# A change to a kernel

A Trainium2 kernel in raw Bass for eight cores. Each change is traced through the code before it is run; then its result is given, and at the end why.

## The inputs

From the reference program:

~~~python
D_MODEL = 1024
BATCH = 4
SEQ = 4096
DEPTH = 1
N_MEM = 256
CONV_WIDTH = D_MODEL
CONV_K = 3
POOL_WINDOWS = (2, 4, 8, 16)
POOL_GROUPS = len(POOL_WINDOWS)
POOL_WIDTH = D_MODEL
POOL_GROUP_DIM = POOL_WIDTH // POOL_GROUPS
X_HEADS = 4
X_HEAD_DIM = D_MODEL // X_HEADS
X_WIDTH = X_HEADS * X_HEAD_DIM
N_BRANCH = 3
D_FF = ((8 * D_MODEL // 3 + 255) // 256) * 256
EPS = 1e-6
IN_SPLITS = (CONV_WIDTH, CONV_WIDTH, CONV_WIDTH, POOL_WIDTH, X_WIDTH, D_MODEL, D_MODEL, D_MODEL)
D_IN = sum(IN_SPLITS)
kernel_name = "hybrid_gated_conv_pool_memxattn_block"
def setup_inputs(seed: int = 0) -> dict:
    key = jax.random.key(seed)
    ks = jax.random.split(key, 20)
    f32 = jnp.float32
    L = DEPTH
    def nrm(k, shape, fan_in):
        return jax.random.normal(k, shape, f32) * (fan_in ** -0.5)
    def gain(k, shape):
        return 1.0 + 0.05 * jax.random.normal(k, shape, f32)
    return {
        "x": jax.random.normal(ks[0], (BATCH, SEQ, D_MODEL), f32),
        "mem": jax.random.normal(ks[1], (BATCH, N_MEM, D_MODEL), f32),
        "norm_mix": gain(ks[2], (L, D_MODEL)),
        "w_in": nrm(ks[3], (L, D_MODEL, D_IN), D_MODEL),
        "conv_w": nrm(ks[4], (L, CONV_K, CONV_WIDTH), CONV_K),
        "w_conv_out": nrm(ks[5], (L, CONV_WIDTH, D_MODEL), CONV_WIDTH),
        "w_pool": nrm(ks[6], (L, POOL_GROUPS, POOL_GROUP_DIM, POOL_GROUP_DIM), POOL_GROUP_DIM),
        "pool_scale": gain(ks[7], (L, POOL_WIDTH)),
        "norm_mem": gain(ks[8], (L, D_MODEL)),
        "w_kv": nrm(ks[9], (L, D_MODEL, 2 * X_WIDTH), D_MODEL),
        "w_xattn_out": nrm(ks[10], (L, X_WIDTH, D_MODEL), X_WIDTH),
        "w_out": nrm(ks[11], (L, D_MODEL, D_MODEL), D_MODEL),
        "norm_ffn": gain(ks[12], (L, D_MODEL)),
        "w_gate": nrm(ks[13], (L, D_MODEL, D_FF), D_MODEL),
        "w_up": nrm(ks[14], (L, D_MODEL, D_FF), D_MODEL),
        "w_down": nrm(ks[15], (L, D_FF, D_MODEL), D_FF),
        "norm_final": gain(ks[16], (D_MODEL,)),
    }
~~~

## The kernel

This version passes the check below. Parts that the changes do not touch are left out, as marked.

~~~python
import numpy as np
import concourse.bass as bass
import concourse.mybir as mybir
from concourse.bass_utils import run_bass_kernel_spmd
F32 = mybir.dt.float32
BF16 = mybir.dt.bfloat16
AF = mybir.ActivationFunctionType
ALU = mybir.AluOpType
AX = mybir.AxisListType
P = 128
D = 1024
KC = 8
# ... lines 13 to 19 stand in the diff
DIN = 8192
DFF = 2816
NF = DFF // P
NMEM = 256
SW = 2048
RING = 12
# ... lines 26 to 34 stand in the diff
    def __init__(self, nc, known):
        self.nc, self.known = nc, known
        self.handles, self.count, self.over = {}, {}, {}
    def handle(self, sem):
        if sem not in self.handles:
            self.handles[sem] = self.nc.alloc_semaphore(sem)
        return self.handles[sem]
    def done(self, sem, *steps, by=1):
        self.count[sem] = self.count.get(sem, 0) + by
        for s in steps:
            assert s not in self.over, s
            self.over[s] = (sem, self.count[sem])
        return self.handle(sem), by
    def dma(self, sem, *steps):
        return self.done(sem, *steps, by=16)
    def at(self, *step):
        sem, value = self.known["over"][step] if self.known else ("counting", 1)
        return self.handle(sem), value
class Engine:
    def __init__(self, engine):
        self.engine, self.passed = engine, {}
    def wait_ge(self, sem, value):
        if self.passed.get(sem.name, 0) < value:
            self.passed[sem.name] = value
            self.engine.wait_ge(sem, value)
class Banks:
    def __init__(self):
        self.next, self.base, self.old, self.holder = 0, {}, {}, {}
    def turn(self, n):
        b = self.next
        while b + n > 8:
            b = 0
        self.next = (b + n) % 8
        return b
    def take(self, product, n):
        return self.put(product, self.turn(n), n)
    def put(self, product, b, n):
        self.base[product] = b
        self.old[product] = {self.holder[b + i] for i in range(n) if b + i in self.holder}
        self.holder.update((b + i, product) for i in range(n))
        return b
def ring_places():
    place, before, holder = {}, {}, {}
    turn, kept = 0, set()
# ... lines 79 to 87 left out
    def conv(hf, g):
        new(*[("in", hf, o, g) for o in (C_A, U_A, B_A)])
# ... lines 90 to 114 left out
    kept.update(place[("td", n)] for n in range(4))
    new(*[("gu", 0, c) for c in range(9, NF)])
    new(*[("as", n) for n in AS])
    new(*[("gu", 1, c) for c in range(NF)])
# ... lines 119 to 125 stand in the diff
W_DOWN = ((0, 2, 22), (11, 2, 40), (3, 2, 24), (14, 2, 42), (7, 2, 32), (18, 2, 36), (9, 2, 34), (20, 2, 38),
          (5, 2, 26), (16, 2, 28), (2, 1, 30), (13, 1, 31))
W_DOWN_AT = {k + i: a + i for k, n, a in W_DOWN for i in range(n)}
W_DOWN_C = (3, 4, 5, 6, 7, 9, 8, 10, 11, 12, 13, 13)
W_DOWN_FREED = (None, None, None, None, 0, 2, 1, 3, 4, 6, 7, 7)
D_GROUPS = ((0, 2), (3, 2), (7, 2), (9, 2), (5, 2), (2, 1))
# ... lines 132 to 138 stand in the diff
STAT.update({("mem", mt): 9 + mt for mt in range(2)})
STAT.update({("b", i): 11 + i for i in range(NT)})
# ... lines 141 to 144 left out
HB_TURN = {user: n for n, user in enumerate(HB_USERS)}
TMP_OF = {("y", 0, i): t for i, t in enumerate((5, 1, 6, 4, 0, 5, 1, 6))}
TMP_OF.update({("y", 1, i): t for i, t in enumerate((5, 4, 0, 1, 6, 5, 4, 0))})
PLACE, BEFORE = ring_places()
BANKS_C = ((2, 0, 4), (4, 2, 0), (0, 4, 2), (2, 0, 4), (0, 2, 4), (2, 4, 0), (4, 0, 2), (0, 2, 4))
BANKS_M = tuple(((2, 4, 0), (4, 0, 2), (0, 2, 4))[j % 3] for j in range(8))
ROLES = ((0, 1, 5, 4, 6), (0, 4, 5, 1, 6))
def emit(nc, known):
    steps = Steps(nc, known)
    done, dma, at = steps.done, steps.dma, steps.at
    banks = Banks()
    def din(name, shape):
        return nc.dram_tensor(name, list(shape), F32, kind="ExternalInput")
    x_d = din("x", (HALO + 2 * TM, D))
    mem_d = din("mem", (NMEM, D))
    gains_d = din("gains", (4, P, D))
# ... lines 161 to 181 left out
    HA = sb("hA", (P, KC, HC), BF16)
    AR = sb("arena", (P, 44 * 1024), BF16)
    T = [sb("tmp%d" % i, (P, TH), F32) for i in range(7)]
    gBs = [sb("gB%d" % i, (P, D), F32) for i in range(2)]
# ... lines 186 to 191 left out
    sm = sb("smx", (P, 48), F32)
# ... lines 193 to 196 left out
    def atoms(a0, n):
        return AR[:, a0 * 1024:(a0 + n) * 1024]
    def eight(a0):
        return atoms(a0, 8).rearrange("p (k t) -> p k t", k=8)
    zT, PT, mT, HB = eight(0), eight(8), eight(16), eight(24)
# ... lines 202 to 216 left out
    def bank(b, n=1):
        return PS[:, b * 512:(b + n) * 512]
    def of(product, n=2):
        return bank(banks.base[product], n)
    def quarter(product, q):
        return PS[:, banks.base[product] * 512 + q * 256:banks.base[product] * 512 + (q + 1) * 256]
# ... lines 223 to 229 stand in the diff
        return rg(slot, kc * 256 + c0, kc * 256 + c0 + P)
    def h_view(hf, kc, a, n):
        return HA[:, kc, TOK0 + a:TOK0 + a + n] if hf == 0 else HB[:, kc, a:a + n]
    def c_tile(i):
        return HA[:, :, TOK0 + i * P:TOK0 + (i + 1) * P]
    def hbt(user):
        return hb[HB_TURN[user] % 4]
    def hb_sem(user):
        return "hb%d_transposed" % (HB_TURN[user] % 4)
    def hb_last(user):
        return HB_USERS[HB_TURN[user] - 4]
    def st(norm, which, n=1, rows=P):
# ... lines 242 to 248 left out
        return small[:, 32 + g * 16: 32 + (g + 1) * 16]
    def ca_of(j):
# ... lines 251 to 258 stand in the diff
        return thirds(product) if hf == 0 else of(product)
    def pool_tiles(w):
        out, src, k = [], 4, 1
        while k < w:
            dst = 5 if src in (4, 6) else 6
            out.append((src, dst, k))
            src, k = dst, 2 * k
# ... lines 266 to 292 left out
    def act_sum(hf, p, n):
        if n == "S2":
# ... lines 295 to 297 left out
        k = (p % 2 * 3 + ("S1", "S3", "S4").index(n)) * KD * P
        return HA[:, :, :].rearrange("p k t -> p (k t)")[:, k:k + KD * P].rearrange("p (k t) -> p k t", k=KD)
# ... lines 300 to 305 stand in the diff
        k = ("T1", "T2", "T3", "T4").index(n)
        if q == "C":
            tile = T[5][:, 0:TM].bitcast(BF16) if 1 <= j < 5 else atoms(38, 2)
        else:
            tile = atoms(32 if q == "X" else 34, 2)
# ... lines 311 to 329 left out
    L, R = slice(0, 512), slice(512, 1024)
    def tensor(engine):
        pe = Engine(engine)
        def room(product, n, b=None):
            b = banks.take(product, n) if b is None else banks.put(product, b, n)
            for old in sorted(banks.old[product], key=str):
                pe.wait_ge(*at("emptied", old))
            return b
        def matmuls(mms):
            ins = None
            for (o, l, r, s0, s1) in mms:
                ins = engine.matmul(o, l, r, start=s0, stop=s1)
# ... lines 342 to 345 left out
        def transposed(product, user, rows, b=None):
            b = room(product, 1, b)
            pt = bank(b).bitcast(BF16).rearrange("p (k t) -> p k t", k=8)
            src = hbt(user)
            ins = None
            for kc in range(KC):
                ins = engine.transpose(pt[:, kc, 0:rows], src[:rows, kc * P:(kc + 1) * P], ident[:rows, :rows])
            return ins
        def tile(i, b=None):
            pe.wait_ge(*at("a normed", i))
            pe.wait_ge(*at("ident"))
            transposed(("tp", i), ("tp", i), HALO if i == 0 else P, b).then_inc(*done("start_ps", ("tp", i)))
        def first_c(j, k):
            off, n = FIRST[k]
            o = PS[:, (3 * j + k) * 512:(3 * j + k) * 512 + n]
            room(("C", 0, j, k), 1, 3 * j + k)
            pe.wait_ge(*at("loaded", ("in", 0, C_A, 0)))
            for i in ((0, 1, 2, 3), (4, 5, 6), (7, 8))[k]:
                pe.wait_ge(*at("h", 0, i))
            matmuls([(o, lw(("in", 0, C_A, 0), kc, j * P), h_view(0, kc, off - HALO, n), kc == 0, kc == KC - 1)
# ... lines 366 to 372 stand in the diff
                                 view(kc, i * step - off, step), kc == 0, kc == KC - 1) for kc in kcs for i in range(n)])
            if between is None:
# ... lines 375 to 378 left out
        def project(kind, hf, j, slot, sem, history=False, between=None, at_bank=None):
            pe.wait_ge(*at("loaded", slot))
            for i in range(NT):
                pe.wait_ge(*at("h", hf, i + 1 if hf == 0 else i))
            over_tokens((kind, hf, j), slot, j % 2, lambda kc, a, n: h_view(hf, kc, a, n), history, between, at_bank).then_inc(
                *done(sem, (kind, hf, j), *([("used", slot)] if j % 2 else [])))
        def mem_tiles(mt):
            pe.wait_ge(*at("mem normed", mt))
            transposed(("tpm", mt), ("tpm", mt), P).then_inc(*done("start_ps", ("tpm", mt)))
        def kv(v):
            for hlf in range(2):
                b = room(("kv", v, hlf), 2)
                for mt in range(2):
                    pe.wait_ge(*at("memT", mt))
                for g in range(2):
                    pe.wait_ge(*at("loaded", ("kv", 4 * v + 2 * hlf + g)))
                matmuls([(PS[:, b * 512 + q * 256:b * 512 + (q + 1) * 256],
                          lw(("kv", 4 * v + 2 * hlf + q // 2), kc, (q % 2) * P), memT[:, kc, :], kc == 0, kc == KC - 1)
                         for q in range(4) for kc in range(KC)]).then_inc(
                    *done("fold_ps", ("kv", v, hlf), *[("used", ("kv", 4 * v + 2 * hlf + g)) for g in range(2)]))
        def a_fold():
            for n in range(8):
                h, hlf = n // 2, n % 2
                b = room(("afold", n), 2)
                pe.wait_ge(*at("kT", 1))
                pe.wait_ge(*at("loaded", ("qT", h)))
                matmuls([(PS[:, b * 512 + q * 256:b * 512 + (q + 1) * 256],
                          rg(("qT", h), dc * D + (hlf * 4 + q) * P, dc * D + (hlf * 4 + q + 1) * P), kT[:, 2 * h + dc, :],
                          dc == 0, dc == 1) for q in range(4) for dc in range(2)]).then_inc(
                    *done("fold_ps", ("afold", n), *([("used", ("qT", h))] if hlf else [])))
        def fold(g, which, hlf):
            slot = ("pT", g) if which == 0 else ("xo", g)
            b = room(("fold", g, which, hlf), 2)
            pe.wait_ge(*at("loaded", slot))
            if which == 0:
                pe.wait_ge(*at("wpool"))
            else:
                pe.wait_ge(*at("vT", 1))
            mms = []
            for q in range(4):
                kc = hlf * 4 + q
                o = PS[:, b * 512 + q * 256:b * 512 + (q + 1) * 256]
                for c2 in range(2):
                    if which == 0:
                        l, r = rg(slot, c2 * D + kc * P, c2 * D + (kc + 1) * P), wpool[:, g, c2, :]
                    else:
                        h, mc = kc // 2, kc % 2
                        l = vT[:, 2 * h + c2, mc * P:(mc + 1) * P]
                        r = rg(slot, (2 * h + c2) * 256, (2 * h + c2 + 1) * 256)
                    mms.append((o, l, r, c2 == 0, c2 == 1))
            matmuls(mms).then_inc(*done("fold_ps", ("fold", g, which, hlf), *([("used", slot)] if hlf else [])))
        def score(hf, i):
            b = room(("score", hf, i), 2, BANKS_C[4 + i // 2][(1, 0)[i % 2]] if hf else None)
            if hf == 0:
                pe.wait_ge(*at("A", 6))
                pe.wait_ge(*at("A", 7))
            else:
                pe.wait_ge(*at("A back"))
                pe.wait_ge(*at("h", 1, i))
# ... lines 438 to 443 stand in the diff
                project("PC", hf, j, ("PC", hf, g), "merge_ps", hf == 0)
            project("Ga", hf, j, ("in", hf, G_A, g), "merge_ps")
# ... lines 446 to 460 left out
        def pair_product(q, name, j, bk, w, x, first, *used):
            ins = None
            for k in range(4):
                ins = engine.matmul(bank(bk), w(k), x(k), start=first and k == 0, stop=k == 3, skip_group_check=True)
# ... lines 465 to 476 left out
        def pair_begin(q, j):
            even = pair_slots(q, j // 2)[0]
# ... lines 479 to 489 left out
        def pair_middle(q, j):
            even, odd = pair_slots(q, j // 2)
# ... lines 492 to 507 left out
        def merge_pairs(j):
# ... lines 509 to 516 left out
            over_tokens(("co", 1, j), ("co", 1, g), j % 2, lambda kc, a, n: zT[:, kc, a:a + n], False,
                        at_bank=BANKS_M[j][2]).then_inc(
# ... lines 519 to 523 left out
            over_tokens(("VO", 1, j), ("VO", 1, g), j % 2, lambda kc, a, n: V_PT[1][:, kc, a:a + n], False,
                        at_bank=BANKS_M[j][0]).then_inc(
# ... lines 526 to 535 left out
        def product(name, hf, c, bk, w, x, first, *used):
            ins = None
            for k in range(4):
                ins = engine.matmul(bank(bk), w(k), x(k), start=first and k == 0, stop=k == 3, skip_group_check=True)
# ... lines 540 to 574 left out
        def down_product(hf, p, name, bk, x, w, first, *used):
            ins = None
            for m in range(KD):
                if (name, p, m) == ("P1", 0, 5):
                    last_product(hf, NF - 1)
                ins = engine.matmul(bank(bk), x[:, m, :], w(m), start=first and m == 0, stop=m == KD - 1,
                                    skip_group_check=True)
# ... lines 582 to 639 left out
        for nb in range(2):
# ... lines 641 to 664 left out
        banks.next = 7
        for jj in range(2):
            project("U", 0, jj, ("in", 0, U_A, 0), "conv_ps", True)
            project("B", 0, jj, ("in", 0, B_A, 0), "conv_ps")
            if jj == 0:
                mem_tiles(0)
                mem_tiles(1)
        kv(0)
        def conv(hf, j, a=None, b=None, c=None):
            g = j // 2
            project("C", hf, j, ("in", hf, C_A, g), "conv_ps", hf == 0)
            if a:
                a()
            project("U", hf, j, ("in", hf, U_A, g), "conv_ps", hf == 0)
            if b:
                b()
            project("B", hf, j, ("in", hf, B_A, g), "conv_ps")
            if c:
                c()
        conv(0, 2)
# ... lines 685 to 697 stand in the diff
            merge_chunk(0, j)
            if j in (0, 2, 4):
                for which in range(2):
                    for hlf in range(2):
                        fold(j // 2 + 1, which, hlf)
        for j in range(8):
# ... lines 704 to 713 left out
            project("B", 1, j, ("in", 1, B_A, j // 2), "conv_ps", between=(lambda: pair_end("C", 3)) if j == 3 else None,
                    at_bank=BANKS_C[j][0 if j < 3 else 2])
# ... lines 716 to 721 left out
        for hf in range(2):
# ... lines 723 to 733 left out
    def scalar(engine):
        act = Engine(engine)
        def fn(out, in_, func, **kw):
            return engine.activation(out=out, in_=in_, func=func, **kw)
# ... lines 738 to 742 left out
        def a_squares(i):
            src, rows = a_source(i)
# ... lines 745 to 808 left out
        def keep_kv(v):
            dst, name = ((kT, "kT"), (vT, "vT"))[v]
            for hlf in range(2):
                act.wait_ge(*at("kv", v, hlf))
                fn(dst[:, hlf * 4:(hlf + 1) * 4, :].rearrange("p k t -> p (k t)"), of(("kv", v, hlf)), AF.Copy).then_inc(
                    *done("take_act", (name, hlf), ("emptied", ("kv", v, hlf))))
        def softmax(hf, i):
            ex, c = T[5 + i % 2], (i % 4) * 12
            act.wait_ge(*at("maximum", hf, i))
            if i >= 2:
                act.wait_ge(*at("probabilities", hf, i - 2))
            elif hf == 1:
                act.wait_ge(*(at("CU", 1, 3) if i else at("CP4", 4)))
            else:
                act.wait_ge(*at("a normed", 0))
            for h in range(4):
# ... lines 825 to 830 stand in the diff
            if BEFORE[slot]:
                act.wait_ge(*at("used", BEFORE[slot]))
                if BEFORE[slot][0] in ("PC", "VO"):
                    act.wait_ge(*at("stored", BEFORE[slot]))
            fn(rg(slot, 0, 1024), of(("fold", g, which, 0)), AF.Copy).then_inc(
# ... lines 836 to 850 stand in the diff
                    fn(mT[:, 0:4, (n // 2) * 256:(n // 2 + 1) * 256], of(("afold", n)).rearrange("p (k m) -> p k m", k=4),
                       AF.Copy, scale=1.0 / 16.0).then_inc(*done("take_act", ("A", n), ("emptied", ("afold", n))))
            if j == 4:
                keep_kv(1)
        def gate(kind, hf, j, tile):
            act.wait_ge(*at(kind, hf, j))
            fn(T[tile][:, 0:TM], of((kind, hf, j)), AF.Sigmoid).then_inc(
                *done("gate_act", (kind + " gate", hf, j), ("emptied", (kind, hf, j))))
        def b_squares(i):
            act.wait_ge(*at("b", i))
            act.wait_ge(*at(*hb_last(("h", 1, i))))
            fn(hbt(("h", 1, i))[:, :], xb(i), AF.Square, accum_out=st(("b", i), 0)).then_inc(
# ... lines 863 to 866 left out
        def gate_a(hf, j):
            if j >= 1:
                act.wait_ge(*at("A merged", hf, j - 1))
            else:
                act.wait_ge(*at("CU", hf, 6))
            gate("Ga", hf, j, 0)
# ... lines 873 to 879 stand in the diff
        def merge_chunk(j):
            if j == 7:
# ... lines 882 to 1013 left out
        def gate_up(hf, c):
            kept = T[roles(hf, c)[0]]
# ... lines 1016 to 1087 left out
        for hf in range(2):
# ... lines 1089 to 1093 left out
    def vector(engine):
        dve = Engine(engine)
        def tt(out, in0, in1, op):
            return engine.tensor_tensor(out=out, in0=in0, in1=in1, op=op)
        def scaled(dst, src, norm, gi, rows=P):
            return engine.scalar_tensor_tensor(out=dst, in0=src, scalar=st(norm, 2, 1, rows), in1=gBs[gi][:rows, :],
                                               op0=ALU.mult, op1=ALU.mult)
        def a_norm(i):
            src, rows = a_source(i)
# ... lines 1103 to 1110 left out
        def a_take(i):
            dve.wait_ge(*at("tp", i))
            pt = bank(banks.base[("tp", i)]).bitcast(BF16).rearrange("p (k t) -> p k t", k=8)
            dst, src = (HA[:, :, TOK0 - HALO:TOK0], pt[:, :, 0:HALO]) if i == 0 else (c_tile(i - 1), pt)
# ... lines 1115 to 1117 left out
        for nb in range(2):
            dve.wait_ge(*at("gain", nb))
            engine.tensor_copy(out=gBs[0][:, nb * 512:(nb + 1) * 512], in_=bank(banks.base[("gain", nb)])).then_inc(
                *done("take_dve", ("first gain", nb), ("emptied", ("gain", nb))))
# ... lines 1122 to 1161 left out
                tt(T[1][:, HALO:TH], pair_odd_tile("C", j), ca_of(j)[:, HALO:TH], ALU.mult).then_inc(
                    *done("conv_dve", ("CU", 1, j)))
# ... lines 1164 to 1195 left out
        def maximum(hf, i):
            c = (i % 4) * 12
            dve.wait_ge(*at("score", hf, i))
            if i >= 4:
                dve.wait_ge(*at("exp", hf, i - 4))
            engine.tensor_reduce(out=sm[:, c:c + 4], in_=of(("score", hf, i)).rearrange("p (h m) -> p h m", h=4),
                                 axis=AX.X, op=ALU.max, negate=True).then_inc(*done("soft_dve", ("maximum", hf, i)))
        def probabilities(hf, i):
            c, ex, user = (i % 4) * 12, T[5 + i % 2], ("pt", hf, i)
            dve.wait_ge(*at("exp", hf, i))
            engine.reciprocal(out=sm[:, c + 8:c + 12], in_=sm[:, c + 4:c + 8]).then_inc(*done("soft_dve", ("1/sum", hf, i)))
            dve.wait_ge(*at("1/sum", hf, i))
            dve.wait_ge(*at(*hb_last(user)))
# ... lines 1209 to 1214 stand in the diff
            if BEFORE[slot]:
                dve.wait_ge(*at("used", BEFORE[slot]))
                if BEFORE[slot][0] in ("PC", "VO"):
                    dve.wait_ge(*at("stored", BEFORE[slot]))
            dve.wait_ge(*at("folded 0", g, which))
# ... lines 1220 to 1238 stand in the diff
                    engine.tensor_scalar(out=mT[:, 4:8, (n // 2) * 256:(n // 2 + 1) * 256],
# ... lines 1240 to 1245 stand in the diff
            out = {m: h_sums[m].rearrange("p (k t) -> p k t", k=4)[:, :, c] for m in h_sums}
            for i in (2 * part, 2 * part + 1, 2 * part + 4, 2 * part + 5):
                dve.wait_ge(*at("h", 1, i))
            for which in range(2):
                dve.wait_ge(*at("fold", 3, which, 1))
            tt(out["S1"], x21, x22, ALU.add).then_inc(*done("sum_dve", ("h S1", part)))
            tt(out["S3"], x11, x21, ALU.subtract).then_inc(*done("sum_dve", ("h S3", part)))
            dve.wait_ge(*at("h S1", part))
            tt(out["S2"], out["S1"], x11, ALU.subtract).then_inc(*done("sum_dve", ("h S2", part)))
            dve.wait_ge(*at("h S2", part))
            tt(out["S4"], x12, out["S2"], ALU.subtract).then_inc(*done("sum_dve", ("h sums", part)))
        def pair_sums(q, j):
            even, odd = pair_slots(q, j // 2)
# ... lines 1259 to 1281 left out
        def pair_odd(q, j, k):
            out, kept = pair_odd_tile(q, j), pair_kept(q)
# ... lines 1284 to 1363 left out
        def pooled(hf, j):
# ... lines 1365 to 1372 left out
            ins = engine.scalar_tensor_tensor(out=po[:, 0:TM], in0=T[last][:, HALO:TH], scalar=1.0 / w, in1=up[:, HALO:TH],
                                              op0=ALU.mult, op1=ALU.subtract)
            if hf == 0:
# ... lines 1376 to 1380 left out
                ins = tt(po[:, 0:16], tmp16[:, :], up[:, HALO:HALO + 16], ALU.subtract)
            ins.then_inc(*done("merge_dve", ("pooled", hf, j)))
            return po
        def x_sums(hf, p):
# ... lines 1385 to 1390 left out
            tt(x_sum("S1", p), x21, x22, ALU.add)
            tt(x_sum("S3", p), x11, x21, ALU.subtract).then_inc(*done("sum_dve", ("x sums taken", hf, p)))
            dve.wait_ge(*at("x sums taken", hf, p))
# ... lines 1394 to 1400 stand in the diff
            dve.wait_ge(*at("o", hf, i))
            dve.wait_ge(*at("o x", hf, i))
            x1 = x1_home(i) if hf else xb(i)
            tt(x1, of(("o", hf, i)), x1, ALU.add).then_inc(*done("res_dve", ("x1", hf, i), ("emptied", ("o", hf, i))))
        def norm2(user, name, src):
            dve.wait_ge(*at("root", *name))
            engine.reciprocal(out=st(name, 2), in_=st(name, 1)).then_inc(*done("norm_dve", ("rstd",) + name))
            dve.wait_ge(*at("rstd", *name))
            dve.wait_ge(*at("third gain"))
            scaled(hbt(user)[:, :], src, name, 0).then_inc(*done("norm_dve", ("normed",) + name))
# ... lines 1411 to 1510 left out
        def up_1(hf, c):
            kept, up = roles(hf, c)[:2]
# ... lines 1513 to 1518 left out
        def up_2(hf, c):
            kept, up = roles(hf, c)[:2]
# ... lines 1521 to 1676 left out
        for hf in range(2):
# ... lines 1678 to 1686 left out
    def gpsimd(engine):
        pool = Engine(engine)
        def load(slot, src):
            old = BEFORE[slot]
# ... lines 1691 to 1702 left out
        engine.dma_start(out=ident[:, :], in_=ident_d.ap()).then_inc(*dma("ident_loaded", ("ident",)))
# ... lines 1704 to 1716 left out
        engine.dma_start(out=atoms(42, 2), in_=w_pool_d.ap()).then_inc(*dma("wpool_loaded", ("wpool",)))
# ... lines 1718 to 1758 left out
    def sync(engine):
        sp = Engine(engine)
# ... lines 1761 to 1764 left out
        engine.dma_start(out=grow, in_=gains_d[0, 0:1, :]).then_inc(*dma("grow_loaded", ("grow",)))
        engine.dma_start(out=T[6][0:HALO, 0:D], in_=x_d[0:HALO, :]).then_inc(*dma("x0_loaded", ("x", 0)))
        for i in range(NT):
            engine.dma_start(out=xs(i), in_=x_rows(i)).then_inc(*dma("x%d_loaded" % (i + 1), ("x", i + 1)))
        engine.dma_start(out=small[:, :], in_=small_d.ap()).then_inc(*dma("small_loaded", ("small",)))
        engine.dma_start(out=gBs[1][:, :], in_=gains_d[1]).then_inc(*dma("gain1_loaded", ("second gain",)))
        for mt in range(2):
            engine.dma_start(out=xb(2 + mt), in_=mem_d[mt * P:(mt + 1) * P, :]).then_inc(
                *dma("xb%d_loaded" % (2 + mt), ("mem", mt)))
        sp.wait_ge(*at("A", 6))
        sp.wait_ge(*at("A", 7))
# ... lines 1776 to 1783 stand in the diff
        def store_fold(g, which):
            slot, scr = (("PC", "VO")[which], 0, g), (pc_scr, vo_scr)[which]
            sp.wait_ge(*at("loaded", slot))
            engine.dma_start(out=scr[g], in_=rg(slot, 0, SW)).then_inc(
                *dma("%s%d_stored" % (slot[0], g), ("stored", slot)))
        def load_b(i):
            if i in (2, 3):
                sp.wait_ge(*at("mem normed", i - 2))
            if i >= 4:
                sp.wait_ge(*at("b normed", i - 4))
            engine.dma_start(out=xb(i), in_=x_rows(NT + i)).then_inc(*dma("xb%d_loaded" % (i % 4), ("b", i)))
        def load_o(hf, i):
# ... lines 1796 to 1801 left out
            else:
                sp.wait_ge(*at("x1 stored", 0, i - 4 if hf == 0 else i + 4))
                sp.wait_ge(*at("normed", "o", i - 4 if hf == 0 else i + 4))
                if hf == 1 and i != 2:
                    sp.wait_ge(*{0: at("XP4", 7), 1: at("AP4", 7), 3: at("A odd 2", 7)}[i])
            engine.dma_start(out=x1_home(i) if hf else xb(i), in_=x_rows(hf * NT + i)).then_inc(
                *dma(x1_sem(hf, i) + "_loaded", ("o x", hf, i)))
        def store_x1(hf, i):
            sp.wait_ge(*at("x1", hf, i))
            engine.dma_start(out=x1_scr[hf, i], in_=x1_home(i) if hf else xb(i)).then_inc(
                *dma(x1_sem(hf, i) + "_stored", ("x1 stored", hf, i)))
        def keep_c(i):
# ... lines 1814 to 1830 stand in the diff
                for i in (first, first + 1):
                    sp.wait_ge(*at("b normed", i))
                    if i >= 1:
                        sp.wait_ge(*at("h", 1, i - 1))
                    transpose(("h", 1, i), HB[:, :, i * P:(i + 1) * P])
                if first < 4:
                    sp.wait_ge(*at("h", 1, first + 1))
                    for i in (first + 4, first + 5):
                        load_b(i)
# ... lines 1840 to 1845 stand in the diff
                store_fold(j // 2 + 1, 0)
                store_fold(j // 2 + 1, 1)
        sp.wait_ge(*at("VO", 0, 7))
        sp.wait_ge(*at("A stored"))
        engine.dma_start(out=atoms(8, 8), in_=a_scr.ap()).then_inc(*dma("a_loaded", ("A back",)))
        for i in range(NT + 2):
            if i >= 2:
                sp.wait_ge(*at("normed", "o", i - 2))
# ... lines 1854 to 1915 left out
        for hf in range(2):
# ... lines 1917 to 1933 left out
def _host_inputs(inputs):
    f = lambda a: np.ascontiguousarray(np.asarray(a, dtype=np.float32))
    x = f(inputs["x"])
    mem = f(inputs["mem"])
    B, S, _ = x.shape
# ... lines 1939 to 1987 left out
    in_maps, (B, S) = _host_inputs(inputs)
# ... lines 1989 to 1997 left out
~~~

## The check

Each version is built for the chip and then run in the instruction-level simulator with its race detector on. The run must end, and the outputs must be finite and agree with the reference within bounds. A version can fail by a data race, a semaphore race, a deadlock, NaN or inf, wrong values, a read of memory that it has not written, or a refusal by the build. The simulator fills memory that was never written with NaN and refuses most reads of bytes that still belong to an earlier tile.

## Change 1, to the kernel above

~~~diff
--- before.py
+++ after.py
@@ -13,7 +13,7 @@
 TM = 1024
 HALO = 20
 TH = TM + HALO
-B3 = TH // 3
+CU_BEFORE = 2
 TOK0 = 32
 HC = TOK0 + TM
 NT = TM // P
@@ -26,9 +26,12 @@
 EPS = 1e-6
 N_CORES = 8
 B_A, C_A, U_A, G_A, G_P, G_X = 0, 1, 2, 5, 6, 7
-FIRST = ((0, HALO + 3 * P), (HALO + 3 * P, 3 * P), (HALO + 6 * P, 2 * P))
+FIRST = ((HALO - CU_BEFORE, CU_BEFORE + 3 * P), (HALO + 3 * P, 3 * P), (HALO + 6 * P, 2 * P))
 LASTB = ((512, 512), (0, 512))
 CO = (0, 4, 1, 5, 2, 6, 3, 7)
+def before_first(kind, j):
+    reach = (2 << j // 2) - 1 if kind == "PC" else CU_BEFORE
+    return -(-(TM + reach) // 3) * 3 - TM
 XS = ("S1", "S2", "S3")
 AS = ("S1", "S4", "S3")
 class Steps:
@@ -119,7 +122,7 @@
     return place, before
 def hb_users():
     users = [("tp", i) for i in range(NT + 1)] + [("tpm", mt) for mt in range(2)]
-    users += [("pt", 0, i) for i in range(NT)] + [("h", 1, i) for i in range(NT)]
+    users += [("pt", 0, i) for i in CO] + [("h", 1, i) for i in range(NT)]
     users += [("c", 0, i) for i in range(NT)] + [("pt", 1, i) for i in range(NT)]
     return users + [("x1 kept", i) for i in range(NT)]
 KD = NF // 2
@@ -132,7 +135,7 @@
 D_STEPS = [(g, n) for g in range(6) for n in ("T3", "T2", "T4", "T1")]
 D_AT = {**{c: 1 for c in range(6, 12)}, **{c: 2 for c in range(12, NF - 1)}}
 X1_SQUARES = {4: (0, 1), 5: (2, 3), 6: (4, 5), 7: (6, 7)}
-X1_ROOT = {5: 0, 7: 1}
+X1_ROOT = {5: 0, 8: 1}
 X1_SCALED = {5: (0, 1), **{c: (c - 4,) for c in range(6, 12)}}
 NST = 56
 STAT = {("a", i): i for i in range(NT + 1)}
@@ -223,7 +226,8 @@
     def part(product, n):
         return PS[:, banks.base[product] * 512:banks.base[product] * 512 + n]
     def thirds(product):
-        return of(product, 3).rearrange("p (n c) -> p n c", n=3)[:, :, 0:B3]
+        step = (TM + before_first(product[0], product[2])) // 3
+        return of(product, 3).rearrange("p (n c) -> p n c", n=3)[:, :, 0:step]
     def rg(slot, a, b):
         return ring[:, PLACE[slot], a:b]
     def lw(slot, kc, c0):
@@ -251,8 +255,8 @@
         return T[0 if j % 2 == 0 else 3]
     def a_source(i):
         return (T[6][0:HALO, 0:D], HALO) if i == 0 else (xs(i - 1), P)
-    def lo_of(hf):
-        return 0 if hf == 0 else HALO
+    def lo_of(hf, kind="C", j=0):
+        return HALO - before_first(kind, j) if hf == 0 else HALO
     def like(ap, hf):
         return ap.rearrange("p (n c) -> p n c", n=3) if hf == 0 else ap
     def projected(product, hf):
@@ -300,6 +304,13 @@
     scrap = gBs[0]
     h_sums = {"S1": atoms(40, 2), "S2": atoms(42, 2), "S3": wx[1], "S4": wx[0]}
     pair_sets = {"C": ((1, C_A), (1, U_A)), "X": ((1, G_X), None), "A": ((1, G_A), (1, G_P))}
+    KO = gBs[1][:, :]
+    a_sums = {"T2": atoms(32, 2), "T3": atoms(34, 2), "T4": atoms(36, 2), "T1": atoms(38, 2)}
+    first_sums = {"S1": atoms(24, 2), "S2": atoms(26, 2), "S3": atoms(28, 2), "S4": atoms(30, 2)}
+    def a_block(kh, nb):
+        return mT[:, kh * 4:(kh + 1) * 4, nb * 512:(nb + 1) * 512]
+    def first_block(tk, kh):
+        return HA[:, kh * 4:(kh + 1) * 4, TOK0 + tk * 512:TOK0 + (tk + 1) * 512]
     def pair_slots(q, g):
         return tuple(("PC", 1, g) if p is None else ("in",) + p + (g,) for p in pair_sets[q])
     def pair_sum(q, j, n):
@@ -366,7 +377,8 @@
                      for kc in range(KC)]).then_inc(
                 *done("conv_ps", ("C", 0, j, k), *([("used", ("in", 0, C_A, 0))] if (j, k) == (1, 2) else [])))
         def over_tokens(product, slot, jj, view, history, between=None, at_bank=None):
-            n, step, off = (3, B3, HALO) if history else (2, 512, 0)
+            off = before_first(product[0], product[2]) if history else 0
+            n, step = (3, (TM + off) // 3) if history else (2, 512)
             b = room(product, n, at_bank)
             def steps_of(kcs):
                 return matmuls([(PS[:, (b + i) * 512:(b + i) * 512 + step], lw(slot, kc, jj * P),
@@ -438,6 +450,46 @@
             matmuls([(bank(b + hp), h_view(hf, kc, i * P, P), V_A[hf][:, kc, hp * 512:(hp + 1) * 512],
                       kc == 0, kc == KC - 1) for kc in range(KC) for hp in range(2)]).then_inc(
                 *done("score_ps", ("score", hf, i)))
+        def score_product(name, p, bk, x, w, first):
+            ins = None
+            for k in range(4):
+                ins = engine.matmul(bank(bk), x(k), w(k), start=first and k == 0, stop=k == 3, skip_group_check=True)
+            ins.then_inc(*done("score_ps", ("s" + name, p)))
+        def score_x(tk, kh, p):
+            return lambda k: h_view(0, kh * 4 + k, (tk * 4 + p) * P, P)
+        def score_sum(n, p):
+            return lambda k: first_sums[n][:, k * 512 + p * P:k * 512 + (p + 1) * P]
+        def score_a(kh, nb):
+            return lambda k: a_block(kh, nb)[:, k, :]
+        def score_t(n):
+            return lambda k: a_sums[n][:, k * 512:(k + 1) * 512]
+        def scores_begin(p):
+            b = banks.turn(2)
+            room(("s even", p), 1, b)
+            banks.put(("s seeded", p), b + 1, 1)
+            pe.wait_ge(*at("A", 6))
+            pe.wait_ge(*at("A", 7))
+            score_product("P1", p, b, score_x(0, 0, p), score_a(0, 0), True)
+            o = room(("s odd", p), 1)
+            pe.wait_ge(*at("a T1"))
+            pe.wait_ge(*at("first S1"))
+            score_product("P5", p, o, score_sum("S1", p), score_t("T1"), True)
+        def scores_middle(p):
+            b, o = banks.base[("s even", p)], banks.base[("s odd", p)]
+            pe.wait_ge(*at("sP1 copied", p))
+            pe.wait_ge(*at("a T2"))
+            pe.wait_ge(*at("first S2"))
+            score_product("P6", p, b + 1, score_sum("S2", p), score_t("T2"), False)
+            score_product("P2", p, b, score_x(0, 1, p), score_a(1, 0), False)
+            pe.wait_ge(*at("sP5 kept", p))
+            pe.wait_ge(*at("first S4"))
+            score_product("P3", p, o, score_sum("S4", p), score_a(1, 1), False)
+            pe.wait_ge(*at("sP1+P6 kept", p))
+            score_product("P7", p, b + 1, score_sum("S3", p), score_t("T3"), False)
+        def scores_end(p):
+            pe.wait_ge(*at("s odd 2", p))
+            pe.wait_ge(*at("a T4"))
+            score_product("P4", p, banks.base[("s seeded", p)], score_x(1, 1, p), score_t("T4"), False)
         def merge_chunk(hf, j):
             g = j // 2
             if j == 7:
@@ -685,13 +737,13 @@
         a_fold()
         conv(0, 3)
         for j in range(4, 8):
-            k = 2 * (j - 4)
-            def ahead(j=j, k=k):
+            def middle(j=j):
                 if j >= 6:
                     fold(0, j - 6, 0)
                     fold(0, j - 6, 1)
-                score(0, k)
-            conv(0, j, a=ahead, c=lambda k=k: score(0, k + 1))
+                scores_middle(j - 4)
+            scores_begin(j - 4)
+            conv(0, j, a=middle, b=lambda j=j: scores_end(j - 4))
             if j == 4:
                 kv(1)
         for j in range(8):
@@ -825,6 +877,34 @@
                 ins = fn(ex[:, h * 256:(h + 1) * 256], quarter(("score", hf, i), h), AF.Exp, bias=sm[:, c + h:c + h + 1],
                          scale=1.0, accum_out=sm[:, c + 4 + h:c + 5 + h])
             ins.then_inc(*done("exp_act", ("exp", hf, i), ("emptied", ("score", hf, i))))
+        def scores_keep(p):
+            b = banks.base[("s even", p)]
+            act.wait_ge(*at("sP1", p))
+            for old in sorted(banks.old[("s seeded", p)], key=str):
+                act.wait_ge(*at("emptied", old))
+            fn(bank(b + 1), bank(b), AF.Copy).then_inc(*done("pair_act", ("sP1 copied", p)))
+            act.wait_ge(*at("sP5", p))
+            act.wait_ge(*(at("exp", 0, p - 1) if p else at("mem normed", 1)))
+            fn(KO[:, R], of(("s odd", p), 1), AF.Copy).then_inc(*done("pair_act", ("sP5 kept", p)))
+        def scores_keep_2(p):
+            act.wait_ge(*at("sP6", p))
+            fn(KO[:, L], of(("s seeded", p), 1), AF.Copy).then_inc(*done("pair_act", ("sP1+P6 kept", p)))
+        def exponentials(p, odd):
+            c = p % 2 * 24
+            act.wait_ge(*at("maximum", 0, p, odd))
+            if p:
+                act.wait_ge(*at("probabilities", 0, p + 3))
+            else:
+                act.wait_ge(*at("a normed", 0))
+            for n in range(4):
+                t, h = n // 2, n % 2 + 2 * odd
+                src = KO[:, n * 256:(n + 1) * 256] if odd else quarter(("s even", p), n)
+                ins = fn(T[5 + t][:, h * 256:(h + 1) * 256], src, AF.Exp, bias=sm[:, c + 4 * odd + n:c + 4 * odd + n + 1],
+                         scale=1.0, accum_out=sm[:, c + 8 + 4 * odd + n:c + 9 + 4 * odd + n])
+            if odd:
+                ins.then_inc(*done("exp_act", ("exp", 0, p, 1)))
+            else:
+                ins.then_inc(*done("exp_act", ("exp", 0, p), ("emptied", ("s even", p)), ("emptied", ("s seeded", p))))
         def fold0(g, which):
             act.wait_ge(*at("fold", g, which, 0))
             slot = (("PC", "VO")[which], 0, g)
@@ -836,15 +916,18 @@
                 *done("take_act", ("folded 0", g, which), ("emptied", ("fold", g, which, 0))))
         keep_kv(0)
         for j in range(2, 8):
+            if j >= 4:
+                scores_keep(j - 4)
             keep_c(0, j)
+            if j >= 6:
+                fold0(0, j - 6)
             if j >= 4:
-                if j >= 6:
-                    fold0(0, j - 6)
-                softmax(0, 2 * (j - 4))
+                scores_keep_2(j - 4)
+                exponentials(j - 4, 1)
             tap0(0, j)
+            if j >= 4:
+                exponentials(j - 4, 0)
             keep_b(j)
-            if j >= 4:
-                softmax(0, 2 * (j - 4) + 1)
             if j == 2:
                 for n in range(0, 8, 2):
                     act.wait_ge(*at("afold", n))
@@ -873,7 +956,7 @@
         def keep_pooled(j):
             act.wait_ge(*(at("pooled", 0, j - 1) if j else at("z", 0, 7)))
             act.wait_ge(*at("PC", 0, j))
-            fn(like(T[4][:, lo_of(0):TH], 0), projected(("PC", 0, j), 0), AF.Copy).then_inc(
+            fn(like(T[4][:, lo_of(0, "PC", j):TH], 0), projected(("PC", 0, j), 0), AF.Copy).then_inc(
                 *done("gate_act", ("up", 0, j), ("emptied", ("PC", 0, j))))
             act.wait_ge(*at("up", 0, j))
             fn(ust[:, j, :], T[4][:, TH - 16:TH], AF.Copy).then_inc(*done("gate_act", ("up stash", j)))
@@ -1209,6 +1292,72 @@
             tt(hbt(user).rearrange("p (h m) -> p h m", h=4), ex[:, 0:D].rearrange("p (h m) -> p h m", h=4),
                sm[:, c + 8:c + 12].unsqueeze(2).broadcast_to((P, 4, 256)), ALU.mult).then_inc(
                 *done("soft_dve", ("probabilities", hf, i)))
+        def a_sum(n):
+            out = a_sums[n].rearrange("p (k t) -> p k t", k=4)
+            t1, t2 = [a_sums[m].rearrange("p (k t) -> p k t", k=4) for m in ("T1", "T2")]
+            if n == "T3":
+                for m in range(8):
+                    dve.wait_ge(*at("A", m))
+                a, b = a_block(1, 1), a_block(0, 1)
+            elif n == "T1":
+                a, b = a_block(0, 1), a_block(0, 0)
+            elif n == "T2":
+                dve.wait_ge(*at("a T1"))
+                a, b = a_block(1, 1), t1
+            else:
+                dve.wait_ge(*at("a T2"))
+                a, b = a_block(1, 0), t2
+            tt(out, a, b, ALU.subtract).then_inc(*done("sum_dve", ("a " + n,)))
+        def first_sum(n):
+            out, s1, s2 = [first_sums[m].rearrange("p (k t) -> p k t", k=4) for m in (n, "S1", "S2")]
+            if n == "S1":
+                for i in range(1, NT + 1):
+                    dve.wait_ge(*at("h", 0, i))
+                a, b = first_block(1, 0), first_block(1, 1)
+            elif n == "S3":
+                a, b = first_block(0, 0), first_block(1, 0)
+            elif n == "S2":
+                dve.wait_ge(*at("first S1"))
+                a, b = s1, first_block(0, 0)
+            else:
+                dve.wait_ge(*at("first S2"))
+                a, b = first_block(0, 1), s2
+            tt(out, a, b, ALU.add if n == "S1" else ALU.subtract).then_inc(*done("sum_dve", ("first " + n,)))
+        def scores_odd(p):
+            c = p % 2 * 24
+            dve.wait_ge(*at("sP3", p))
+            dve.wait_ge(*at("sP1+P6 kept", p))
+            tt(KO[:, L], of(("s odd", p), 1), KO[:, L], ALU.add).then_inc(
+                *done("pair_dve", ("s odd 1", p), ("emptied", ("s odd", p))))
+            dve.wait_ge(*at("sP7", p))
+            dve.wait_ge(*at("sP5 kept", p))
+            tt(KO[:, R], of(("s seeded", p), 1), KO[:, R], ALU.add).then_inc(*done("pair_dve", ("s odd 2", p)))
+            dve.wait_ge(*at("s odd 1", p))
+            dve.wait_ge(*at("s odd 2", p))
+            engine.tensor_reduce(out=sm[:, c + 4:c + 8], in_=KO.rearrange("p (n m) -> p n m", n=4), axis=AX.X, op=ALU.max,
+                                 negate=True).then_inc(*done("soft_dve", ("maximum", 0, p, 1)))
+        def scores_even(p):
+            c = p % 2 * 24
+            dve.wait_ge(*at("sP2", p))
+            dve.wait_ge(*at("sP4", p))
+            engine.tensor_reduce(out=sm[:, c:c + 4], in_=of(("s even", p)).rearrange("p (n m) -> p n m", n=4), axis=AX.X,
+                                 op=ALU.max, negate=True).then_inc(*done("soft_dve", ("maximum", 0, p, 0)))
+        def pair_probabilities(p):
+            c = p % 2 * 24
+            dve.wait_ge(*at("exp", 0, p))
+            dve.wait_ge(*at("exp", 0, p, 1))
+            engine.reciprocal(out=sm[:, c + 16:c + 24], in_=sm[:, c + 8:c + 16]).then_inc(
+                *done("soft_dve", ("1/sum", 0, p)))
+            dve.wait_ge(*at("1/sum", 0, p))
+            for t in range(2):
+                user = ("pt", 0, p + 4 * t)
+                dve.wait_ge(*at(*hb_last(user)))
+                for o in range(2):
+                    ins = tt(hbt(user)[:, o * 512:(o + 1) * 512].rearrange("p (h m) -> p h m", h=2),
+                             T[5 + t][:, o * 512:(o + 1) * 512].rearrange("p (h m) -> p h m", h=2),
+                             sm[:, c + 16 + 4 * o + 2 * t:c + 18 + 4 * o + 2 * t].unsqueeze(2).broadcast_to((P, 2, 256)),
+                             ALU.mult)
+                ins.then_inc(*done("soft_dve", ("probabilities", 0, p + 4 * t)))
         def fold1(g, which):
             slot = (("PC", "VO")[which], 0, g)
             dve.wait_ge(*at("fold", g, which, 1))
@@ -1220,19 +1369,26 @@
             engine.tensor_copy(out=rg(slot, 1024, 2048), in_=of(("fold", g, which, 1))).then_inc(
                 *done("take_dve", ("loaded", slot), ("emptied", ("fold", g, which, 1))))
         for j in range(2, 8):
+            if j == 2:
+                first_sum("S1")
+                first_sum("S3")
+            if j == 3:
+                a_sum("T3")
+                a_sum("T1")
+            if j >= 6:
+                fold1(0, j - 6)
             if j >= 4:
-                k = 2 * (j - 4)
-                if j >= 6:
-                    fold1(0, j - 6)
-                if k:
-                    probabilities(0, k - 1)
-                maximum(0, k)
+                scores_odd(j - 4)
             c_times_u(0, j)
+            if j >= 4:
+                scores_even(j - 4)
             taps(0, j)
             times_b(0, j)
             if j >= 4:
-                maximum(0, k + 1)
-                probabilities(0, k)
+                pair_probabilities(j - 4)
+            if j == 3:
+                a_sum("T2")
+                a_sum("T4")
             if j == 2:
                 for n in range(1, 8, 2):
                     dve.wait_ge(*at("afold", n))
@@ -1240,6 +1396,8 @@
                                          in0=of(("afold", n)).rearrange("p (k m) -> p k m", k=4),
                                          scalar1=1.0 / 16.0, scalar2=None, op0=ALU.mult).then_inc(
                         *done("take_dve", ("A", n), ("emptied", ("afold", n))))
+                first_sum("S2")
+                first_sum("S4")
         def h_sum(part):
             c = slice(part * 256, part * 256 + 256)
             x11, x12, x21, x22 = [h_block(tk, kh)[:, :, c] for tk in range(2) for kh in range(2)]
@@ -1394,7 +1552,6 @@
             tt(x_sum("S2", p), x_sum("S1", p), x11, ALU.subtract).then_inc(*done("sum_dve", ("x S2", hf, p)))
             dve.wait_ge(*at("x S2", hf, p))
             tt(x21, x12, x_sum("S2", p), ALU.subtract).then_inc(*done("sum_dve", ("x sums", hf, p)))
-        probabilities(0, 7)
         for j in range(8):
             merge_chunk(0, j)
         def o_add(hf, i):
@@ -1776,8 +1933,9 @@
         engine.dma_start(out=a_scr.ap(), in_=atoms(16, 8)).then_inc(*dma("a_stored", ("A stored",)))
         def turn_probabilities(hf, i):
             sp.wait_ge(*at("probabilities", hf, i))
-            if i >= 1:
-                sp.wait_ge(*at("pt", hf, i - 1))
+            before = CO.index(i) - 1 if hf == 0 else i - 1
+            if before >= 0:
+                sp.wait_ge(*at("pt", hf, CO[before] if hf == 0 else before))
             if hf == 1:
                 sp.wait_ge(*at("o", 0, NT - 1))
             transpose(("pt", hf, i), V_PT[hf][:, :, i * P:(i + 1) * P])
@@ -1814,17 +1972,18 @@
             sp.wait_ge(*at("normed", "x1", i))
             user = ("x1 kept", i)
             engine.dma_start(out=c_scr[i], in_=hbt(user)[:, :]).then_inc(*dma(hb_sem(user), user))
-        for i in range(7):
-            if i == 3:
-                for n in range(4):
-                    load_b(n)
-                sp.wait_ge(*at("mem normed", 1))
-                engine.dma_start(out=gBs[1][:, :], in_=gains_d[3]).then_inc(*dma("gain1_loaded", ("fourth gain",)))
+        for n, i in enumerate(CO):
+            if n == 4:
                 store_fold(0, 0)
-            if i == 5:
+            if n == 6:
                 store_fold(0, 1)
+                sp.wait_ge(*at("sP7", 3))
+                load_b(0)
+                load_b(1)
             turn_probabilities(0, i)
-        turn_probabilities(0, 7)
+        sp.wait_ge(*at("sP4", 3))
+        load_b(2)
+        load_b(3)
         for j in range(8):
             if j in (2, 3, 5, 6):
                 first = {2: 0, 3: 2, 5: 4, 6: 6}[j]
@@ -1840,6 +1999,8 @@
             if j == 6:
                 sp.wait_ge(*at("b normed", 7))
                 engine.dma_start(out=gBs[0][:, :], in_=gains_d[2]).then_inc(*dma("gain0_loaded", ("third gain",)))
+                sp.wait_ge(*at("exp", 0, 3, 1))
+                engine.dma_start(out=gBs[1][:, :], in_=gains_d[3]).then_inc(*dma("gain1_loaded", ("fourth gain",)))
                 for i in range(3):
                     load_o(0, i)
             if j in (0, 2, 4):
~~~

### Trace

1. The hunks in order:
   - `before_first` and `CU_BEFORE` replace `B3`: history widths for C, U, PC; `FIRST`, `thirds`, `lo_of`.
   - `hb_users` puts `("pt",0,i)` in the order `CO`.
   - `X1_ROOT` moves one key from 7 to 8.
   - New buffers: `KO` (gBs[1]), `a_sums` (atoms 32-39), `first_sums` (atoms 24-31).
   - PE: seven block products per p, with banks from `banks.turn(2)` and a `room(...,1)`; the j=4..7 loop is rearranged.
   - ACT: `scores_keep`, `scores_keep_2`, `exponentials`. DVE: sums, `scores_odd`, `scores_even`, `pair_probabilities`; `probabilities(0,7)` goes.
   - SP: transposes in `CO` order; `load_b` and the gBs[1] load move later.

2. Widths. For C and U, reach 2 gives ceil(1026/3)*3-1024 = 2 and a step of 342. For PC, reach 1, 3, 7, 15 gives 2, 5, 8, 17 and steps 342, 343, 344, 347. All are at most 20 and 512, so views stay in the halo and in one bank. `lo_of(0)` = 18 and TH-18 = 1026 = 3*342, which matches `thirds`. `FIRST[0]` = (18, 386) reads `HA` from TOK0-2, covered by halo tile 0. The column ranges that `pooled` uses are in left-out lines. Nothing visible fails.

3. Is the block algebra right? S1=x21+x22, S2=S1-x11, S3=x11-x21, S4=x12-S2; T1=a12-a11, T2=a22-T1, T3=a22-a12, T4=a21-T2. Bank b holds P1+P2 = C11. Bank b+1 holds the copied P1 +P6 +P7 +P4 = C21. `KO` L is (P5+P3)+(P1+P6) = C12, and R is (P1+P6+P7)+P5 = C22. Signs are right. `exponentials` sends n//2 to T[5+t] and n%2+2*odd to the head, which fits.

4. Are the DVE sums ready for the PE? S1, S3, S2, S4 are emitted in j=2 and T3, T1, T2, T4 in j=3, all counted on `sum_dve` by one engine. `pe.wait_ge(*at("a T2"))` comes after T3 in count, so P7's T3 is covered. `a_sum("T3")` waits for all eight A. The placements of `memT`, `kT`, `vT` against atoms 24-39 are left out and stay undecided.

5. Hb order. Turns 11..18 are now `CO` = 0,4,1,5,2,6,3,7. `pair_probabilities(p)` writes p then p+4, and SP transposes in the same order, each after its predecessor in `CO`. The turns agree.

6. Banks, run by hand from `banks.next = 7`; the turn wraps to 0 when b+n>8.
   - U(0,0) takes 3: 0-2. B takes 3-4. The two mem tiles take 5 and 6. U(0,1): 0-2, B: 3-4. kv(0): 5-6, then 0-1; next = 2.
   - conv 2: C 2-4, U 5-7, B 0-1; next = 2. a_fold is eight pairs 2,4,6,0,2,4,6,0; next = 2. conv 3 is as conv 2; next = 2.
   - j=4: s even 2, s seeded 3, s odd 4; C 5-7, U 0-2, B 3-4; kv(1) 5-6 and 0-1; next = 2.
   - j=5: s 2, 3, odd 4; C 5-7, U 0-2, B 3-4; next = 5.
   - j=6: `turn(2)` gives 5; s even 5, s seeded 6, odd 7; next = 0. C(0,6) takes 0-2; next = 3.

7. Does `scores_begin` itself wait on anything circular? At p=0 the old holders of 2-4 are C(0,3), emptied by ACT earlier; at p=2 those of 5-7 are C(0,5). The seeded bank's wait is on ACT in `scores_keep`, for that earlier C, whose evacuation ACT has already issued. No cycle here.

8. Are the written-bits of the seeded bank set? P6 has `first=False`, and ACT's copy sets no bits: the Trainium skill (PSUM page) says only TensorE changes them and a first matmul clears the whole bank. At p=0 bank 3 last held one third of C(0,3): columns 0-341 set, 342-511 clear. P6 then overwrites columns 342-511, dropping P1. The same holds for bank 6 at p=2 (C(0,5)); at p=1 bank 3 last held B(0,4), all 512 columns, so it is safe. This would make wrong scores in two of four steps, if the run gets to its comparison.

9. j=6 continued, in `middle`. The order is `fold(0, j - 6, 0)`, `fold(0, j - 6, 1)`, then `scores_middle(j - 4)`. The first fold, `room(...,2)`, takes 3-4 (held by B(0,5)); next = 5. The second fold takes 5-6. Who holds those? `banks.put` left `("s even", 2)` on 5 and `("s seeded", 2)` on 6. So `room` makes the PE wait on `at("emptied", ("s even", 2))` and the seeded one.

10. Who signals it? Only `exponentials(2, 0)`: `done("exp_act", ("exp", 0, p), ("emptied", ("s even", p)), ("emptied", ("s seeded", p)))`. It waits for `at("maximum", 0, p, odd)` with odd=0, from `scores_even(2)`, which waits for `at("sP2", 2)` and `at("sP4", 2)`. P2 is issued in `scores_middle(2)` and P4 in `scores_end(2)`, both behind the second fold on the PE's own stream.

11. Can an earlier increment release the wait? `exp_act` is incremented by ACT alone in program order; the value asked for is that of `("exp",0,2)`, later than everything from p=0 and p=1. `Engine.wait_ge` skips only values already passed, and the PE has not passed this one: B(0,5) and U(0,5) are emptied under other steps. So the PE waits, ACT waits for DVE, and DVE waits for the PE. The cycle does not depend on timing.

12. Remaining places. The gBs[1] reload waits for `("exp",0,3,1)`, after all `KO` readers. `load_b(0)` and `load_b(1)` wait on `sP7` of 3, and `load_b(2)`, `load_b(3)` on `sP4` of 3. `KO[:, R]` is rewritten only after `exp` of p-1. New PE operands go to PSUM in 512 columns, and new DVE tensor ops have at most one PSUM input.

13. Weighing. The written-bit loss of step 8 needs the run to end before it shows. The cycle of steps 9-11 stops the PE at j=6 on every schedule, so the run should never finish; a deadlock is forecast ahead of wrong values.

Verdict before the run: it deadlocks (chance of passing: 3 in 100).

### Result

The version deadlocked.

~~~text
DeadlockException: Deadlock detected!
simulate(): machine quiescent with 5 timeline(s) still parked — deadlock:
  Core 0: PE waits for ACT, ACT waits for DVE, DVE waits for PE.
  Core 0: PE is stuck at I-661 (EventSemaphore, just before kernel.py:352): exp_act (Sem125) is 1 and must be >= 2. ACT I-6148 (Activation, kernel.py:789) would add 1, but comes 6 instructions after I-6142, where ACT is stuck; 14 more instructions would add to it.
  Core 0: ACT is stuck at I-6142 (EventSemaphore, just before kernel.py:844): conv_dve (Sem111) is 20 and must be >= 21. DVE I-7487 (TensorTensor, kernel.py:1180) would add 1, but comes 1 instruction after I-7486, where DVE is stuck; 60 more instructions would add to it.
  Core 0: DVE is stuck at I-7486 (EventSemaphore, just before kernel.py:1180): conv_ps (Sem107) is 17 and must be >= 18. PE I-685 (Matmult, kernel.py:352) would add 1, but comes 24 instructions after I-661, where PE is stuck; 18 more instructions would add to it.
  Core 0: PL is stuck at I-9702 (EventSemaphore, just before kernel.py:1854): conv_ps (Sem107) is 17 and must be >= 22. PE I-685 (Matmult, kernel.py:352) would add 1, but comes 24 instructions after I-661, where PE is stuck; 18 more instructions would add to it.
  Core 0: SP is stuck at I-9959 (EventSemaphore, just before kernel.py:1919): soft_dve (Sem169) is 1 and must be >= 4. DVE I-7491 (TensorReduce, kernel.py:1343) would add 1, but comes 5 instructions after I-7486, where DVE is stuck; 42 more instructions would add to it.
~~~

## Trying a fix

The PE stops at j=4, before the cycle of steps 9-11. `exp_act` 2 is `("exp", 0, 0)`; `conv_ps` 18 is U(0,4): first C 6, then U and B 4, two convs 6, C(0,4) 1. By step 6, `("s even", 0)` holds bank 2 and `room` gives U(0,4) banks 0-2. PE waits for `exponentials(0, 0)`; ACT likely stops in `tap0`, awaiting `CU`, `conv_dve` 21; DVE's `c_times_u` awaits U. P4 also follows U on the PE. The new pair outlives U, but rotation ignores that. j=5 and the second fold at j=6 repeat it. The repair must keep the pair's banks from C, folds and U, and seed a bank whose 512 columns have their bits set (step 8). Banks 0-1, last written by B(0,3), supply both.

~~~diff
--- before.py
+++ after.py
@@ -465,4 +465,5 @@
             return lambda k: a_sums[n][:, k * 512:(k + 1) * 512]
         def scores_begin(p):
+            banks.next = 0
             b = banks.turn(2)
             room(("s even", p), 1, b)
@@ -475,4 +476,5 @@
             pe.wait_ge(*at("first S1"))
             score_product("P5", p, o, score_sum("S1", p), score_t("T1"), True)
+            banks.next = 5
         def scores_middle(p):
             b, o = banks.base[("s even", p)], banks.base[("s odd", p)]
@@ -739,11 +741,14 @@
         for j in range(4, 8):
             def middle(j=j):
+                banks.next = 3
                 if j >= 6:
                     fold(0, j - 6, 0)
                     fold(0, j - 6, 1)
                 scores_middle(j - 4)
+                banks.next = 2
             scores_begin(j - 4)
             conv(0, j, a=middle, b=lambda j=j: scores_end(j - 4))
             if j == 4:
+                banks.next = 2
                 kv(1)
         for j in range(8):
~~~

Each j uses even 0, seeded 1, odd 2, C 5-7, folds 3-4 and 5-6, U 2-4 and B 5-6. U waits only for the odd tile, a fold or an earlier product, all emptied before `CU`. `kv(1)` takes 2-5, so bank 1 keeps all its bits. The final turn is 7, as in the passing version, so merge banks stay the same. Left-out aliases of atoms 24-39 and of gBs[1] may still hide a race. Chance of passing: 77 in 100.

The patched version passed the check.

The run confirms that the cycle is gone and that nothing it hid fails this check; the patched version was not run on a chip. The patch cures the fault. It gives up the rotation: from p=1 on, `scores_begin(p)` waits for `exponentials(p - 1, 0)`, and from j=5 on, C(0,j) waits for B(0,j-1) to be emptied. The `tap0` stop and the aliases were guesses at left-out lines. Reserving bank 1 for the written bits was not tested alone.

## Why change 1 failed

The deciding rule is in the code: each queue runs in order, and `room` waits for every old holder of a bank. An open product must therefore not lie on a bank that is taken by something issued before its closing matmul, or by a later product that an engine awaits ahead of emptying it.

Before the change, the first `softmax` of each j ran before `tap0` and the second after `keep_b`, and neither needed a product issued after its own score. The waits are real semaphore waits, so a chip would hang too.

The trace in hindsight. The outcome was right but the place wrong: steps 9-11 find a real cycle of the same kind at j=6, which this run never reaches.

Step 6 decided the case and missed it, printing "s even 2" beside "U 0-2" for j=4.

Step 13 is false where it says that the cycle "stops the PE at j=6": the PE stops at j=4.

Step 8's "two of four steps" is miscounted. By the rule that the Trainium skill's PSUM page gives, p=3 is exposed too: the second quarter of the fold in bank 6 clears the bits of columns 0-255. The failing run stopped before any value was compared, so it does not test that doubt. The patched version avoids it, since bank 1 last held all 512 columns of B(0,3) and then only the seeded product; its pass does not show what the old banks would have given.

Step 2 left the column ranges of `pooled` open, and step 4 left some placements undecided, on left-out lines.

To carry over. When a product is kept open in PSUM across other products on the same in-order queue, run the bank allocator through every trip, starting with the first, and check that no later product issued before its closing matmul, or awaited by an engine ahead of emptying it, lands on its banks. One trip is not enough here, since the folds join only from j=6.
